# A change to a kernel

A Trainium2 kernel in raw Bass. Each change is traced through the code before it is run; then its result is given, and at the end why.

## The inputs

From the reference program:

~~~python
D_MODEL = 2048
BATCH = 1
SEQ = 256
DEPTH = 1
CHUNK = 64
HEAD_DIM = 128
N_MIX_HEADS = D_MODEL // HEAD_DIM
SB_HEADS = N_MIX_HEADS // 2
RET_HEADS = N_MIX_HEADS - SB_HEADS
SB_WIDTH = SB_HEADS * HEAD_DIM
RET_WIDTH = RET_HEADS * HEAD_DIM
MIX_WIDTH = SB_WIDTH + RET_WIDTH
IN_WIDTH = 3 * SB_WIDTH + 4 * RET_WIDTH
Q_BLOCK = 128
ROPE_THETA = 10000.0
PEER_HEADS = 8
PEER_KEYS = 128
PEER_EXPERTS = PEER_KEYS * PEER_KEYS
PEER_KEY_DIM = 256
PEER_HALF = PEER_KEY_DIM // 2
PEER_TOPK = 16
PEER_TOKEN_BLOCK = 128
LN_EPS = 1e-5
NORM_EPS = 1e-6
DEEPNORM_ALPHA = (2.0 * DEPTH) ** 0.25
DEEPNORM_BETA = (8.0 * DEPTH) ** -0.25
kernel_name = 'hybrid_sb_retention_peer_block'
_drawn_inputs = setup_inputs
def setup_inputs(seed: int = 0) -> dict:
    key = jax.random.key(seed)
    ks = jax.random.split(key, 14)
    f32 = jnp.float32
    def nrm(k, shape, scale):
        return scale * jax.random.normal(k, shape, f32)
    return {
        'x': jax.random.normal(ks[0], (BATCH, SEQ, D_MODEL), f32),
        'w_in': nrm(ks[1], (DEPTH, D_MODEL, IN_WIDTH), D_MODEL ** -0.5),
        'sb_norm_w': 1.0 + nrm(ks[2], (DEPTH, SB_WIDTH), 0.02),
        'ret_norm_w': 1.0 + nrm(ks[3], (DEPTH, RET_WIDTH), 0.02),
        'w_out': nrm(ks[4], (DEPTH, MIX_WIDTH, D_MODEL), DEEPNORM_BETA * MIX_WIDTH ** -0.5),
        'ln1_w': 1.0 + nrm(ks[5], (DEPTH, D_MODEL), 0.02),
        'ln1_b': nrm(ks[6], (DEPTH, D_MODEL), 0.02),
        'w_pq': nrm(ks[7], (DEPTH, D_MODEL, PEER_HEADS * PEER_KEY_DIM), D_MODEL ** -0.5),
        'sub_keys': nrm(ks[8], (DEPTH, PEER_HEADS, 2, PEER_KEYS, PEER_HALF), PEER_HALF ** -0.5),
        'expert_u': nrm(ks[9], (DEPTH, PEER_EXPERTS, D_MODEL), D_MODEL ** -0.5),
        'expert_v': nrm(ks[10], (DEPTH, PEER_EXPERTS, D_MODEL), DEEPNORM_BETA),
        'ln2_w': 1.0 + nrm(ks[11], (DEPTH, D_MODEL), 0.02),
        'ln2_b': nrm(ks[12], (DEPTH, D_MODEL), 0.02),
    }
def setup_inputs(seed=0):
    import zlib
    import numpy as np
    out = dict(_drawn_inputs(seed))
    spreads = {}
    factors = {'ret_norm_w': 3.145, 'ln2_w': 8.46, 'ln2_b': 8.457, 'sb_norm_w': 2.842}
    for name, (base, spread) in spreads.items():
        noise = np.random.default_rng([zlib.crc32(name.encode()), seed]).standard_normal(out[name].shape)
        drawn = base * np.exp(spread * noise) if base else spread * noise
        out[name] = __import__('jax').numpy.asarray(drawn.astype(out[name].dtype))
    for name, factor in factors.items():
        out[name] = (out[name] * factor).astype(out[name].dtype)
    return out
~~~

## The kernel

This version passes the check below. Parts that the changes do not touch are left out, as marked.

~~~python
from contextlib import ExitStack
import numpy as np
import concourse.bass as bass
from concourse import mybir
P = 128
SEQ, D = 256, 2048
TB = SEQ // P
KT = D // P
HD = 128
SBH, RTH = 8, 8
INW = 3 * SBH * HD + 4 * RTH * HD
CHUNK = 64
PH, PKEYS, TOPK = 8, 128, 16
SETS = 2 * PH
EXPERTS = PKEYS * PKEYS
NT = EXPERTS // P
COLS = 512
# ... lines 18 to 26 left out
Q_V = Q_U + NT * 4
RAWS, SPLITS = 4, 4
PAIRS = NT // 2
# ... lines 30 to 39 left out
FULL, PART = 0, 1
HB = P // 2
DENSE = P + HB
OWN = HB // 2
UT = DENSE + OWN
DOT_SLOTS, DOT_AT = 2, 22
DOTS = OWN * PKEYS // P
HI0, LO0, LOD, HID, WCOLS = 0, DENSE, DENSE + P, 2 * DENSE, 2 * DENSE + HB
STEPS = HB
ROW_SLOTS = 3
UNIT, UNITS, RING, AHEAD = 2 * COLS, 4, 12, 8
# ... lines 51 to 58 left out
HELD_AT = NT - HELD
# ... lines 60 to 72 left out
KEPT = (17, 22, 26, 30, 34, 39, 44)
def layer_kernel(nc, x, w_in, sb_norm_w, ret_norm_w, w_out, ln1_w, ln1_b, w_pq, sub_keys,
                 expert_u, expert_v, ln2_w, ln2_b, tables, small_tables, u_tiles, out):
    f32, f32r, u32 = mybir.dt.float32, mybir.dt.float32r, mybir.dt.uint32
    ACT, ALU, AX = mybir.ActivationFunctionType, mybir.AluOpType, mybir.AxisListType
    ctx = ExitStack()
    with ctx:
        base = 16640
        def at(name, shape, dt, offset):
            return nc.alloc_sbuf_tensor_at(name, [P, *shape], dt, offset=offset)
        A_HI, A_LO = base, base + 16384
        RAW, SPL = base + 32768, base + 49152
        KEEP = base + 65536
        W0 = KEEP + 15872
        act_both = at("act_both", [KT, 2, SEQ], f32r, A_HI)
        act_hi, act_lo = act_both[:, :, 0, :], act_both[:, :, 1, :]
        raw = at("raw", [RAWS, 2, COLS], f32, RAW)
        split_hi = at("split_hi", [SPLITS, COLS], f32r, SPL)
        split_lo = at("split_lo", [SPLITS, COLS], f32r, SPL + 8192)
        small = at("small", [2, P], f32, KEEP)
        places = at("places", [TB, P], u32, KEEP + 1024)
        stats = at("stats", [256], f32, KEEP + 4096)
        moments = at("moments", [TB, RTH, 2], f32, W0 + 127616)
# ... lines 96 to 102 stand in the diff
        halves = at("halves", [4, UT], f32, KEEP + 9216)
        dot_rows = at("dot_rows", [DOTS], u32, KEEP + 8192)
        dots = at("dots", [2, DOTS], f32, KEEP + 12800)
        dot_act = at("dot_act", [HB], f32, KEEP + 13056)
        zeros = at("zeros", [4, SEQ], f32, KEEP + 9216)
        wsplit = at("wsplit", [4, WCOLS], f32r, KEEP + 5120)
        wlast = [at(f"wlast{i}", [WCOLS], f32r, KEEP + (1024, 12800)[i]) for i in range(2)]
        wexp = at("wexp", [NT, DENSE], f32, W0)
        v_hi = at("v_hi", [UNITS, UNIT], f32r, SPL)
        v_tiles = [at(f"v_tile{i}", [UNIT], f32, W0 + 98304 + 4096 * i if i < AHEAD else RAW + 4096 * (i - AHEAD))
                   for i in range(RING)]
        v_lo = [at(f"v_lo{i}", [UNIT], f32r, W0 + 98304 + 4096 * i if i < AHEAD else RAW + 4096 * (i - AHEAD))
                for i in range(RING)]
        proj = at("proj", [TB, INW], f32, W0)
        x_nat = at("x_nat", [TB, D], f32, W0 + 57344)
        mixed = at("mixed", [TB, D], f32, W0 + 73728)
        x1_cols = at("x1_cols", [TB, D], f32, W0 + 73728)
        cst = at("cst", [4608], f32, W0 + 90112)
        norm_w = at("norm_w", [D], f32, W0 + 108544)
        qk_t = at("qk_t", [2, 2, SEQ], f32, W0 + 116736)
        z_sb = at("z_sb", [384], f32, W0 + 120832)
        soft_l = at("soft_l", [384], f32, W0 + 122368)
        soft_p = at("soft_p", [384], f32, W0 + 123904)
# ... lines 126 to 135 left out
        keys_t = at("keys_t", [SETS, PKEYS], f32, W0 + 49152)
        keys_nat = at("keys_nat", [SETS, HD], f32, W0 + 90112)
        scores = at("scores", [TB, SETS, PKEYS], f32, W0 + 98304)
        T0 = W0 + 114688
        idx_f = at("idx_f", [TB * PH, 2, TOPK], f32, T0 + 2048)
        best = at("best", [TB * PH, TOPK], f32, T0 + 4096)
        pos_u = at("pos_u", [TB * PH, TOPK], u32, T0 + 5120)
        pos_i = at("pos_i", [2, TB * PH, TOPK], u32, T0 + 8192)
        cand = at("cand", [TOPK, TOPK], f32, T0 + 10240)
        top_v = at("top_v", [2, TOPK], f32, T0 + 11264)
        rest = at("rest", [256], f32, T0 + 11392)
        gsum = at("gsum", [2, TB * PH], f32, T0 + 14464)
        head_s = at("head_s", [2, 2, PKEYS], f32, W0 + 90112)
        head_i = at("head_i", [2, 2, TOPK], u32, W0 + 92160)
        head_b = at("head_b", [2, TOPK], f32, W0 + 92416)
        head_p = at("head_p", [2, TOPK], u32, W0 + 92544)
        row_sum = at("row_sum", [D], f32, A_HI)
        rows = [at(f"rows{i}", [D], f32, (A_HI + 8192, A_HI + 16384, A_HI + 24576)[i]) for i in range(ROW_SLOTS)]
        row_half = at("row_half", [D], f32, A_HI + 16384)
        low_part = at("low_part", [4, COLS], f32, A_HI + 24576)
        low_moved = at("low_moved", [4, COLS], f32, A_HI + 8192)
        ln2w = at("ln2w", [D], f32, W0)
        ln2b = at("ln2b", [D], f32, W0 + 8192)
# ... lines 159 to 166 stand in the diff
        x1_dram = nc.dram_tensor("x1_dram", (P, TB, D), f32, kind="Internal").ap()
        gate_dram = nc.dram_tensor("gate_dram", (P * NT * DENSE, 1), f32, kind="Internal").ap()
        gate_tiles = gate_dram.rearrange("(p n t) a -> p n (t a)", p=P, n=NT)
        act_dram = nc.dram_tensor("act_dram", (P * NT * OWN, 1), f32, kind="Internal").ap()
        gate_runs = gate_dram.rearrange("(p m) a -> p (m a)", p=P)
        act_tiles = act_dram.rearrange("(p n t) a -> p n (t a)", p=P, n=NT)
        ident, iota = small[:, 0, :], small[:, 1, :]
        cos_t = cst[:, 0:256].rearrange("p (b d) -> p b d", b=TB)
        sin_t = cst[:, 256:512].rearrange("p (b d) -> p b d", b=TB)
        decay = cst[:, 512:3584].rearrange("p (h q) -> p h q", h=RTH)
        tri = cst[:, 3584:3712]
        ones = cst[:, 3712:3840]
        causal = cst[:, 3840:4224]
        masked = cst[:, 4224:4608]
        def sem(name):
            return ctx.enter_context(nc.semaphore(name))
        raw_ready = [sem(f"raw_ready{i}") for i in range(RAWS)]
        hi_ready = sem("hi_ready")
        lo_ready = sem("lo_ready")
        split_free = sem("split_free")
        acc_free = sem("acc_free")
        turned = sem("turned")
        turn_hi = sem("turn_hi")
# ... lines 190 to 224 left out
        picked_in, packed_in = sem("picked_in"), sem("packed_in")
# ... lines 226 to 232 left out
        row_in = [sem(f"row_in{i}") for i in range(ROW_SLOTS)]
        row_used, half_moved, own_summed = sem("row_used"), sem("half_moved"), sem("own_summed")
        low_ready, low_out, low_added, own_rows = (
            sem(n) for n in ("low_ready", "low_out", "low_added", "own_rows"))
        low_in = [sem(f"low_in{q}") for q in range(4)]
        shift_ready, last_scaled = sem("shift_ready"), sem("last_scaled")
        y_last = sem("y_last")
        y_ready = sem("y_ready")
        v_chain, a_chain, g_chain = sem("v_chain"), sem("a_chain"), sem("g_chain")
        MEAN, VAR, RSTD, NHALF, SHIFT, BN, TOKEN, PLACE = 0, 16, 48, 80, 112, 160, 240, 242
        class Chain:
            def __init__(self, eng, s):
                self.eng, self.sem, self.n = eng, s, 0
            def step(self, instruction):
                self.n += 1
                instruction.then_inc(self.sem, 1)
                self.eng.wait_ge(self.sem, self.n)
            def add(self, instruction):
                self.n += 1
                instruction.then_inc(self.sem, 1)
        w_in_v = w_in.rearrange("l (k p) n -> (l p) k n", p=P)
        w_out_v = w_out.rearrange("l (k p) n -> (l p) k n", p=P)
# ... lines 255 to 261 stand in the diff
            return f // 2 % 2, (f // 4 * 2 + f % 2) * 4
        def of_unit(u):
            n = u - 2 * HELD_AT
            j, hf = (u // 2, u % 2) if n < 0 else (HELD_AT + n % HELD, n // HELD)
            return v_v[j * P:(j + 1) * P, hf * UNIT:hf * UNIT + UNIT]
        PQ_RAW = Q_PQ // 8 * DMA1
        U_RAW = PQ_RAW + (Q_U - Q_PQ) // 8 * DMA4
        def raw_free_at(k, pair):
            return pair * 8 + (Q_U + 2 * k + 2)
        block = ctx.enter_context(nc.Block())
        @block.sync
        def _(sp):
            def dense(view, first_q, g, wait, col=None, between=None):
                for kk in range(KT // 2):
                    if between:
                        between(kk)
                    if wait or kk >= RAWS:
                        sp.wait_ge(lo_ready, g * KT + first_q + 2 * kk + 2 - 2 * RAWS)
                    sp.dma_start(raw[:, kk % RAWS, :, :],
                                 view[:, 2 * kk:2 * kk + 2, bass.ds(g * COLS if col is None else col, COLS)]
                                 ).then_inc(raw_ready[kk % RAWS], 16)
            def clear_gates(n):
                sp.dma_start(gate_runs[:, bass.ds(n * (4 * SEQ), 4 * SEQ)], zeros[:, :, :].rearrange("p a t -> p (a t)")
# ... lines 285 to 294 left out
            def by_rows(g, wait, between=None):
                for kk in range(KT // 2):
# ... lines 297 to 300 left out
                    sp.dma_start(raw[:, kk % RAWS, :, :], w_pq_v[:, 2 * kk:2 * kk + 2, bass.ds(g * COLS, COLS)]
                                 ).then_inc(raw_ready[kk % RAWS], 16)
            def u_half(i, k):
                sp.dma_start(raw[:, k, :, :].rearrange("p a b -> p (a b)"), u_tiles[bass.ds(i * (RAWS * P) + k * P, P), :]
# ... lines 305 to 318 left out
            with sp.Fori(1, SB_AT) as g:
                piece = bass.ds(g * PIECE - PIECE, PIECE)
# ... lines 321 to 365 left out
            sp.wait_ge(picked_in, 128)
            sp.wait_ge(topk_done, 2)
            sp.wait_ge(x1_out, X1_OUT)
            for g in range(4):
                sp.dma_start(x1_own[OWN * g:OWN * g + OWN, :], x1_dram[P - OWN:P, PART, :]).then_inc(own_in, 16)
            with sp.Fori(DOT_AT - 1, PREFETCH) as i:
                u_pair(i)
            sp.wait_ge(dot_used, 2 * DOTS)
# ... lines 374 to 393 left out
            sp.dma_start(x1_back[HB:P, PART, :], x1_dram[0:HB, PART, :]).then_inc(x1_in, 16)
            sp.dma_start(x1_back[0:HB, PART, :], x1_dram[HB:P, PART, :]).then_inc(x1_in, 16)
# ... lines 396 to 400 left out
            for b, q, ready, count in ((PART, 2, y_last, 1), (PART, 3, y_last, 2), (PART, 0, y_ready, 1),
                                       (PART, 1, y_last, 3), (FULL, 0, y_ready, 2), (FULL, 1, y_ready, 3),
# ... lines 403 to 405 left out
                if b == PART:
# ... lines 407 to 412 left out
        def _(pe):
# ... lines 414 to 450 left out
            def sb_head(it):
                def after(k):
# ... lines 453 to 471 left out
                    if k == AT_VALUES:
                        pe.wait_ge(a_ready, it + 1)
                        pe.wait_ge(o_out, it)
                        v = bass.ds(it * HD + 2 * SBH * HD, HD)
# ... lines 476 to 666 left out
            def value_tile(j, t, first=False):
                pe.wait_ge(w_lo, j + 1)
                for unit in range(2):
                    hi, lo = v_hi[:, (2 * t + unit) % UNITS, :], v_lo[(2 * t + unit) % RING]
                    pe.wait_ge(v_lo_ready, j * 2 + (unit + 1))
                    for q in (2 * unit, 2 * unit + 1):
                        if first:
                            pe.wait_ge(score_free, NT + q - 1)
                        cols = slice(q % 2 * COLS, q % 2 * COLS + COLS)
                        for b in range(TB):
                            last = value_product(wsplit[:, t % 4, :], q, hi[:, cols], lo[:, cols], b, first, False)
# ... lines 678 to 687 left out
            for half in range(2):
                for t in range(HELD):
                    pe.wait_ge(w_lo, HELD_AT + t + 1) if t < 2 else pe.wait_ge(last_w_lo, t - 1)
                    for q in (2 * half, 2 * half + 1):
                        pe.wait_ge(v_lo_ready, HELD_AT * 2 + half * HELD + t + 1)
                        last = held_product(PART, t, q, t == HELD - 1)
# ... lines 694 to 700 left out
        def _(act):
# ... lines 702 to 735 left out
            def to_proj(stride, first):
                def evacuate(g, parity):
                    act.wait_ge(split_free, g * KT + (KT + SPLITS))
                    nc.scalar.activation(proj[:, :, bass.ds(g * (stride * COLS) + first * COLS, COLS)],
# ... lines 740 to 744 left out
            def sb_head(it):
                def after(q):
# ... lines 747 to 765 left out
                    if q == AT_VALUES + 4:
                        act.wait_ge(o_ready, it + 1)
                        nc.scalar.activation(mixed[:, :, bass.ds(it * HD, HD)],
# ... lines 769 to 840 left out
            def stage_set(h, s):
# ... lines 842 to 844 left out
                nc.scalar.activation(head_s[:, s, :, :], sc3[:, bass.ds(h * 2 + s * SETS, 2), :], ACT.Copy
                                     ).then_inc(set_staged, 1)
            def keep_set(h, s):
                n = h + s * PH
                act.wait_ge(ranked, h * 2 + (s + 1))
                nc.scalar.activation(idx_f[:, bass.ds(n, 1), :, :].rearrange("p a c k -> p (a c) k"), head_i[:, s, :, :],
                                     ACT.Copy)
                nc.scalar.activation(best[:, bass.ds(n, 1), :].rearrange("p a k -> p (a k)"), head_b[:, s, :], ACT.Copy)
                nc.scalar.activation(pos_u[:, bass.ds(n, 1), :].rearrange("p a k -> p (a k)"), head_p[:, s, :],
# ... lines 854 to 893 left out
            def gelu(pair, t, bank):
                act.wait_ge(score_free, pair * 2 + (t + 3))
                row = wexp[:, bass.ds(pair * 2 + t, 1), :].rearrange("p a t -> p (a t)")
# ... lines 897 to 899 left out
            def store_act(pair, t, bank):
# ... lines 901 to 903 left out
                nc.scalar.dma_start(act_tiles[:, bass.ds(n, 1), :].rearrange("p a t -> p (a t)"),
# ... lines 905 to 971 left out
            def split_w(pair):
                slot, j = pair % 2 * 2, 2 * pair
                act.wait_ge(applied, pair + 1)
                if pair == 1:
                    for bank in range(4):
                        act.wait_ge(act_out[bank], 16 + 8 * PAIRS)
                    act.wait_ge(score_free, NT + 2)
# ... lines 979 to 1007 left out
            for i in range(2):
                nc.scalar.activation(wlast[i][:, HID:HID + HB], wexp[:, NT - 2 + i, P:DENSE], ACT.Copy)
                nc.scalar.activation(wlast[i][:, HI0:HI0 + DENSE], wexp[:, NT - 2 + i, 0:DENSE], ACT.Copy
# ... lines 1011 to 1021 left out
            def low_to_sbuf(q):
                act.wait_ge(low_ready, q + 1)
                nc.scalar.activation(low_part[0:HB, q, :], ps[0:HB, 4 * PART + q, :], ACT.Copy, scale=1.0 / ALPHA
                                     ).then_inc(low_out, 1)
            def own_to_psum(q):
                act.wait_ge(low_out, q + 1)
                nc.scalar.activation(ps[0:HB, 4 * PART + q, :], row_sum[0:HB, q * COLS:(q + 1) * COLS], ACT.Copy
# ... lines 1029 to 1040 left out
            scaled(PART, 2)
            scaled(PART, 3)
            scaled(PART, 1)
# ... lines 1044 to 1046 left out
        def _(dve):
# ... lines 1048 to 1071 left out
            def sb_head(it):
                def after(q):
# ... lines 1074 to 1076 left out
                    if q == AT_Z + 7:
# ... lines 1078 to 1083 left out
                        vec.tensor_tensor(soft_p[:, :], soft_p[:, :], causal, ALU.mult).then_inc(spm_ready, 1)
# ... lines 1085 to 1087 left out
                    if q == AT_VALUES + 6:
                        dve.wait_ge(o_out, it + 1)
                        for b in range(TB):
                            vec.bn_stats(bn_sb[:, b, bass.ds(it * 6, 6)], mixed[:, b, bass.ds(it * HD, HD)]
# ... lines 1092 to 1101 left out
            def decayed(it):
# ... lines 1103 to 1105 left out
                vec.tensor_tensor(soft_a[:, p, :], ps[:, 5, 0:384], decay[:, it, :], ALU.mult).then_inc(a_ready, 1)
            def sb_variances():
# ... lines 1108 to 1114 left out
                chain.step(vec.tensor_tensor(own, mean, mean, ALU.mult))
                vec.scalar_tensor_tensor(out=own, in0=own, scalar=NORM_EPS, in1=var, op0=ALU.add, op1=ALU.add
                                         ).then_inc(var_ready, 1)
            def sb_norm(b, h):
                dve.wait_ge(rstd_ready, 1)
                r, cols = RSTD + SBH * b + h, slice(h * HD, h * HD + HD)
                vec.scalar_tensor_tensor(out=mixed[:, b, cols], in0=mixed[:, b, cols], scalar=stats[:, r:r + 1],
                                         in1=norm_w[:, cols], op0=ALU.mult, op1=ALU.mult).then_inc(sb_ready, 1)
# ... lines 1123 to 1138 left out
            def norm_step(step):
                b, part = (step // 4, step % 4) if step < TB * 4 else (step - TB * 4, 4)
                if part < 4:
                    if step == 0:
                        dve.wait_ge(rstd_ready, 2)
                    for it in (2 * part, 2 * part + 1):
                        r = RSTD + RTH * b + it
                        chain.add(vec.tensor_scalar(m4[:, b, SBH + it, :], m4[:, b, SBH + it, :],
                                                    moments[:, b, it, 0:1], stats[:, r:r + 1],
                                                    ALU.subtract, ALU.mult))
                else:
# ... lines 1150 to 1152 left out
                    vec.tensor_tensor(mixed[:, b, ret], mixed[:, b, ret], proj[:, b, INW - RTH * HD:INW], ALU.mult
# ... lines 1154 to 1191 left out
            def residual(g, blocks=range(TB)):
# ... lines 1193 to 1200 left out
                chain.step(vec.scalar_tensor_tensor(out=part, in0=part, scalar=ALPHA, in1=ps[:, 2 * s + b0:2 * s + b1, :],
                                                    op0=ALU.mult, op1=ALU.add))
# ... lines 1203 to 1219 left out
            def block_var(b):
                dve.wait_ge(v_chain, chain.n)
                chain.step(vec.bn_aggr(stats[:, MEAN + 2 * b:MEAN + 2 * b + 2], stats[:, BN + 24 * b:BN + 24 * b + 24]))
                vec.tensor_scalar(stats[:, VAR + b:VAR + b + 1], stats[:, MEAN + 2 * b + 1:MEAN + 2 * b + 2], LN_EPS, None,
                                  ALU.add).then_inc(var_ready, 1)
            def center(n, c0, c1):
                blk, cols = n % 2, slice(n // 2 * 1024, n // 2 * 1024 + 1024)
                part = x_piece(x_nat, n)[:, P * c0:P * c1]
                chain.add(vec.scalar_tensor_tensor(out=part, in0=part, scalar=stats[:, MEAN + 2 * blk:MEAN + 2 * blk + 1],
                                                   in1=ln_w[:, cols][:, P * c0:P * c1], op0=ALU.subtract, op1=ALU.mult))
            def to_columns(n, c0, c1):
                blk, cols = n % 2, slice(n // 2 * 1024, n // 2 * 1024 + 1024)
                dve.wait_ge(v_chain, chain.n)
                some = slice(P * c0, P * c1)
                vec.scalar_tensor_tensor(out=x_piece(x1_cols, n)[:, some], in0=x_piece(x_nat, n)[:, some],
                                         scalar=stats[:, RSTD + blk:RSTD + blk + 1], in1=ln_b[:, cols][:, some],
                                         op0=ALU.mult, op1=ALU.add).then_inc(x1_ready, 1)
# ... lines 1237 to 1284 left out
                def add(self, instruction):
                    self.n += 1
                    instruction.then_inc(v_chain, 1)
                    return self.n
# ... lines 1289 to 1296 left out
            def rank_set(lc, h, s, pair=None):
                n = h * 2 + s
                cols = [head_s[:, s, c, :] for c in range(2)]
# ... lines 1300 to 1305 left out
                top = [lc.add(vec.max(top_v[:, c, 0:8], cols[c])) for c in range(2)]
                left = []
                for c in range(2):
                    lc.until(top[c])
                    lc.add(vec.max_index(head_i[:, s, c, 0:8], top_v[:, c, 0:8], cols[c]))
                    left.append(lc.add(vec.match_replace(half_rest[c], top_v[:, c, 0:8], cols[c], LOWEST)))
# ... lines 1312 to 1347 left out
            def dot(j, slot, half):
                cols = slice(half * UNIT, half * UNIT + UNIT)
                part = u_slots[slot][:, cols]
                vec.scalar_tensor_tensor(out=part, in0=part, scalar=1.0, in1=x1_own[:, cols], op0=ALU.mult, op1=ALU.mult,
                                         accum_out=dots[:, half, bass.ds(j, 1)]).then_inc(dot_used, 1)
# ... lines 1353 to 1363 left out
            def softmax_start():
                dve.wait_ge(set_kept, TB * PH + 2)
                chain.step(vec.tensor_tensor(rest[:, 0:P], ident, iota, ALU.mult))
                chain.step(vec.tensor_reduce(stats[:, TOKEN:TOKEN + 1], rest[:, 0:P], AX.X, ALU.add))
                chain.step(vec.tensor_scalar(stats[:, TOKEN + 1:TOKEN + 2], stats[:, TOKEN:TOKEN + 1], float(P), None, ALU.add))
                chain.add(vec.tensor_scalar(stats[HB:HB + OWN, PLACE:PLACE + 1], stats[HB:HB + OWN, TOKEN:TOKEN + 1],
                                            float(HB), None, ALU.subtract))
                chain.add(vec.tensor_scalar(stats[HB + OWN:P, PLACE:PLACE + 1], stats[HB + OWN:P, TOKEN:TOKEN + 1],
                                            float(HB + OWN), None, ALU.subtract))
                chain.step(vec.tensor_copy(gsum[:, 0, :], best[:, :, 0]))
                vec.tensor_tensor(best[:, :, :], best[:, :, :], gsum[:, 0, :].unsqueeze(2)
                                  .to_broadcast([P, TB * PH, TOPK]), ALU.subtract).then_inc(best_ready, 1)
                chain.step(vec.tensor_scalar(pos_i[:, 0, :, :], pos_u[:, :, :], 4, None, ALU.logical_shift_right))
                chain.step(vec.tensor_scalar(pos_i[:, 1, :, :], pos_u[:, :, :], TOPK - 1, None, ALU.bitwise_and))
                chain.step(vec.tensor_copy(ps[:, 6, :],
# ... lines 1379 to 1385 left out
            def decode(lc, m, s):
                pair = m + (SOFT + 2)
                def compare(h):
                    row = ps[:, 6, bass.ds(m * 2 * TOPK + h * TB * PH * TOPK, 2 * TOPK)]
# ... lines 1390 to 1392 left out
                def select(h):
                    o4 = onehot[h].rearrange("p (a k) j -> p a k j", a=2)
                    return lc.add(vec.tensor_tensor(o4, o4, idx_f[:, bass.ds(m * 2, 2), h, :].unsqueeze(2)
                                                    .to_broadcast([P, 2, TOPK, TOPK]), ALU.mult))
                def collect(h):
                    dst = pick_n[:, h, :, :].rearrange("p b k -> p (b k)")
                    return lc.add(vec.tensor_reduce(dst[:, bass.ds(m * 2 * TOPK, 2 * TOPK)], onehot[h], AX.X,
                                                    ALU.add))
                compared = [compare(h) for h in range(2)]
                lc.until(compared[1])
                selected = [select(h) for h in range(2)]
                add_halves(pair - 1, -1, 1 + 2 * s)
                lc.until(selected[1])
                collected = [collect(h) for h in range(2)]
                add_halves(pair - 1, 0, 2 - 2 * s)
                lc.until(collected[1])
            with dve.Fori(0, TB * PH // 4) as i:
                lc = LoopChain(i, c1, 2 * DEC_STEPS)
                for s in range(2):
                    decode(lc, i * 2 + s, s)
                assert lc.n == 2 * DEC_STEPS
            chain.n += TB * PH // 2 * DEC_STEPS
            def softmax_end():
                dve.wait_ge(exp_ready, 1)
                chain.step(vec.tensor_reduce(gsum[:, 0, :], best[:, :, :], AX.X, ALU.add))
                chain.step(vec.reciprocal(gsum[:, 1, :], gsum[:, 0, :]))
                vec.tensor_tensor(pick_n[:, 2, :, :].rearrange("p b (h k) -> p (b h) k", k=TOPK), best[:, :, :],
                                  gsum[:, 1, :].unsqueeze(2).to_broadcast([P, TB * PH, TOPK]), ALU.mult
                                  ).then_inc(topk_done, 1)
# ... lines 1422 to 1443 stand in the diff
            softmax_end()
            places_out()
            add_halves(PAIRS_A - 1, -1, 1)
            dve.wait_ge(lo_ready, Q_U + 8 * PAIRS_A)
            add_halves(PAIRS_A - 1, 0, 2)
            for k in range(2):
                split_u(PAIRS_A, 2 * k)
                split_u(PAIRS_A, 2 * k + 1)
            dve.wait_ge(x1_out, X1_OUT)
            dve.wait_ge(picked_in, 128)
            with dve.Fori(PAIRS_A // 2, DOT_AT // 2) as i:
                for s in range(2):
                    u_pair(i * 2 + s, s)
            dve.wait_ge(own_in, 64)
            with dve.Fori(DOT_AT // 2, (DOT_AT + DOTS) // 2) as i:
                for s in range(2):
                    u_pair(i * 2 + s, s, i * 2 + (s - DOT_AT))
            dve.wait_ge(dot_used, 2 * DOTS)
            vec.tensor_tensor(dots[:, 0, :], dots[:, 0, :], dots[:, 1, :], ALU.add).then_inc(dot_summed, 1)
            with dve.Fori((DOT_AT + DOTS) // 2, PAIRS // 2 - 1) as i:
                for s in range(2):
                    u_pair(i * 2 + s, s)
            u_pair(PAIRS - 2, 0)
            split_two(PAIRS - 1, 1, 2)
            split_two(PAIRS - 1, 1, 3)
            add_halves(PAIRS - 1, 0, 2)
            def split_w(pair):
                slot, j = pair % 2 * 2, 2 * pair
                dve.wait_ge(w_hi, 2 * pair + 2)
                vec.tensor_tensor(wsplit[:, slot:slot + 2, LO0:LO0 + DENSE], wexp[:, j:j + 2, :],
                                  wsplit[:, slot:slot + 2, HI0:HI0 + DENSE].bitcast(f32), ALU.subtract).then_inc(w_lo, 2)
            def split_v(unit):
                dve.wait_ge(v_hi_ready, unit + 1)
                vec.tensor_tensor(v_lo[unit % RING][:, :], v_tiles[unit % RING][:, :],
                                  v_hi[:, unit % UNITS, :].bitcast(f32), ALU.subtract).then_inc(v_lo_ready, 1)
            def weigh_dots():
                dve.wait_ge(dot_in, 64)
                for half in range(2):
                    some = slice(half * HB + OWN, half * HB + HB)
                    vec.tensor_tensor(picked_w[some, :], dot_act[some, :], picked_gate[some, :], ALU.mult
                                      ).then_inc(dot_weighed, 1)
            def weigh(k):
                part = slice(k * W_GROUP, (k + 1) * W_GROUP)
                dve.wait_ge(act_in[k % 2], 16 * W_GROUP * (k // 2 + 1))
                for half in range(2):
                    some = slice(half * HB, half * HB + OWN)
                    vec.tensor_tensor(picked_w[some, part], picked_act[some, part], picked_gate[some, part], ALU.mult
                                      ).then_inc(weight_ready, 1)
# ... lines 1492 to 1498 stand in the diff
                if j == 0:
                    vec.tensor_scalar(row_sum[:, :], row, weight, None, ALU.mult).then_inc(row_used, 1)
                else:
                    dve.wait_ge(row_used, j)
                    vec.scalar_tensor_tensor(out=row_sum[:, :], in0=row, scalar=weight, in1=row_sum[:, :],
                                             op0=ALU.mult, op1=ALU.add).then_inc(row_used, 1)
            split_w(0)
            for unit in range(3):
                split_v(unit)
            add_halves(PAIRS - 1, 1, 3)
            split_v(3)
            done = 0
            for pair in range(1, HELD_AT // 2):
                split_w(pair)
                for n in range(4):
                    split_v(4 * pair + n)
                    if (n == 1 or n == 3 and pair % 12 == 8) and pair > FIRST_STEP and done < STEPS:
                        if done == 0:
                            weigh_dots()
                        add_row(done)
                        done += 1
            assert done == STEPS, done
            for i in range(2):
                dve.wait_ge(last_w_hi, i + 1)
                vec.tensor_tensor(wlast[i][:, LO0:LO0 + DENSE], wexp[:, NT - 2 + i, :],
# ... lines 1524 to 1531 left out
            def summed(b, q):
                if b == PART:
# ... lines 1534 to 1538 left out
                chain.step(vec.scalar_tensor_tensor(out=acc, in0=x1_back[:, b, q * COLS:(q + 1) * COLS], scalar=ALPHA,
                                                    in1=acc, op0=ALU.mult, op1=ALU.add))
                at_q = BN + 24 * b + 6 * q
                chain.add(vec.bn_stats(stats[:, at_q:at_q + 6], acc))
            def end_var(b):
                dve.wait_ge(v_chain, chain.n)
                chain.step(vec.bn_aggr(stats[:, MEAN + 2 * b:MEAN + 2 * b + 2], stats[:, BN + 24 * b:BN + 24 * b + 24]))
                vec.tensor_scalar(stats[:, VAR + b:VAR + b + 1], stats[:, MEAN + 2 * b + 1:MEAN + 2 * b + 2], LN_EPS, None,
                                  ALU.add).then_inc(var_ready, 1)
            def end_shift(b):
                dve.wait_ge(rstd_ready, RSTDS + (1 if b == PART else 2))
                mean = MEAN + 2 * b
                vec.scalar_tensor_tensor(out=stats[:, SHIFT + b:SHIFT + b + 1], in0=stats[:, mean:mean + 1], scalar=-1.0,
                                         in1=stats[:, RSTD + b:RSTD + b + 1], op0=ALU.mult, op1=ALU.mult
                                         ).then_inc(shift_ready, 1)
            def end_norm(b, q):
                acc, cols = ps[:, 4 * b + q, :], slice(q * COLS, (q + 1) * COLS)
                chain.step(vec.scalar_tensor_tensor(out=acc, in0=acc, scalar=stats[:, MEAN + 2 * b:MEAN + 2 * b + 1],
                                                    in1=ln2w[:, cols], op0=ALU.subtract, op1=ALU.mult))
                vec.scalar_tensor_tensor(out=y_out[:, b, cols], in0=acc, scalar=stats[:, RSTD + b:RSTD + b + 1],
                                         in1=ln2b[:, cols], op0=ALU.mult, op1=ALU.add).then_inc(y_ready, 1)
            dve.wait_ge(x1_in, X1_IN)
            dve.wait_ge(ln2_in, 32)
            for q in range(4):
                summed(PART, q)
            end_var(PART)
            summed(FULL, 0)
            end_shift(PART)
# ... lines 1567 to 1569 left out
            end_norm(PART, 0)
# ... lines 1571 to 1574 left out
        def _(pool):
            chain = Chain(pool, g_chain)
            eng = nc.gpsimd
            eng.memset(stats[:, NHALF:NHALF + 32], -0.5).then_inc(halfexp, 1)
            eng.memset(zeros[:, :, :], 0.0).then_inc(zeros_ready, 1)
            eng.memset(scales[:, 0:1], SCALE).then_inc(scales_ready, 1)
            eng.memset(scales[:, 1:2], 1.0).then_inc(scales_ready, 1)
            def stage_head(it):
                pool.wait_ge(qk_turned, it)
                qk = proj[:, :, 0:2 * SBH * HD].rearrange("p b (a c) -> p a b c", a=2)
                eng.tensor_tensor(stage[:, :, :, :], qk[:, :, :, bass.ds(it * HD, HD)],
                                  scales[:, :].unsqueeze(2).unsqueeze(3).to_broadcast([P, 2, TB, HD]), ALU.mult
# ... lines 1587 to 1590 left out
            def rotary(kind, b, g):
# ... lines 1592 to 1595 left out
                chain.add(eng.tensor_tensor(rot[:, 1, :, 0:half], xs[:, :, half:HD],
                                            sin_t[:, b:b + 1, 0:half].to_broadcast([P, RTH, half]), ALU.mult))
                in_tile(g, 6)
                chain.add(eng.tensor_tensor(rot[:, 1, :, half:HD], xs[:, :, 0:half],
                                            sin_t[:, b:b + 1, half:HD].to_broadcast([P, RTH, half]), ALU.mult))
                in_tile(g, 9)
                chain.step(eng.tensor_tensor(rot[:, 0, :, :], xs,
                                             cos_t[:, b:b + 1, :].to_broadcast([P, RTH, HD]), ALU.mult))
                in_tile(g, 13)
                eng.tensor_tensor(xs, rot[:, 0, :, :], rot[:, 1, :, :], ALU.add).then_inc(rot_ready, 1)
# ... lines 1606 to 1621 left out
            def end_affine(b, q, n):
                pool.wait_ge(last_scaled, SHIFTS + n + 1)
                part, cols = y_out[:, b, q * COLS:(q + 1) * COLS], slice(q * COLS, (q + 1) * COLS)
                chain.step(eng.tensor_tensor(part, part, ln2w[:, cols], ALU.mult))
                eng.tensor_tensor(part, part, ln2b[:, cols], ALU.add).then_inc(y_last, 1)
            pool.wait_ge(halfexp, 1)
            for n in range(6):
                pool.wait_ge(var_ready, n + 1)
                first, w = ((0, 16), (0, 16), (0, 1), (1, 1), (PART, 1), (FULL, 1))[n]
                eng.tensor_tensor(stats[:, RSTD + first:RSTD + first + w], stats[:, VAR + first:VAR + first + w],
                                  stats[:, NHALF:NHALF + w], ALU.pow).then_inc(rstd_ready, 1)
                if n == 1:
                    pool.wait_ge(norms_in, 32)
                    for b in range(TB):
# ... lines 1636 to 1638 left out
                        cols = slice(INW - RTH * HD, INW)
                        eng.tensor_tensor(proj[:, b, cols], proj[:, b, cols], norm_w[:, SBH * HD:D], ALU.mult
                                          ).then_inc(gate_weighted, 1)
                if n == 3:
                    def split_lo_u(pair, q):
                        pool.wait_ge(hi_ready, pair * 8 + (Q_U + q + 1))
                        eng.tensor_tensor(split_lo[:, q % SPLITS, :], raw[:, q // 2, q % 2, :],
                                          split_hi[:, q % SPLITS, :].bitcast(f32), ALU.subtract).then_inc(lo_ready, 1)
                    pool.wait_ge(lo_ready, Q_RANK)
                    with pool.Fori(Q_RANK // 8, Q_U // 8) as i:
                        for q in range(8):
                            pool.wait_ge(hi_ready, i * 8 + (q + 1))
                            eng.tensor_tensor(split_lo[:, q % SPLITS, :], raw[:, q // 2, q % 2, :],
# ... lines 1652 to 1656 left out
                            split_lo_u(i, q)
                    per_head = (TOPK, PACKED)
                    def load_u_row(j):
                        if j >= DOT_SLOTS:
                            pool.wait_ge(dot_used, 2 * (j - DOT_SLOTS) + 2)
                        eng.indirect_dma_start(u_slots[j % DOT_SLOTS][:, :], None, u_v,
                                               bass.IndirectOffsetOnAxis(ap=dot_rows[:, j:j + 1], axis=0)
                                               ).then_inc(u_row_in[j % DOT_SLOTS], 16)
                    def rows_at(h, b, k):
                        n = h * sum(per_head) + b * TOPK + k - h * TOPK
                        j = DOT_SLOTS + (n - 24) // 6
                        return j if n >= 24 and n % 6 == 0 and j < DOTS else 0
                    def scatter(h, b):
                        for k in range(h * TOPK, h * TOPK + per_head[b]):
                            eng.indirect_dma_start(gate_dram,
                                                   bass.IndirectOffsetOnAxis(ap=places[:, b, k:k + 1], axis=0),
                                                   pick_n[:, 2, b, k:k + 1], None, compute_op=ALU.add
                                                   ).then_inc(scattered[b], 16)
                            if rows_at(h, b, k):
                                load_u_row(rows_at(h, b, k))
                    pool.wait_ge(places_ready, 1)
                    pool.wait_ge(topk_done, 2)
# ... lines 1679 to 1688 stand in the diff
                    by_head = pick_n[:, 2, PART, :].rearrange("p (h k) -> p h k", h=PH)
                    eng.dma_start(by_head[HB:P, :, 0:PACKED], by_head[0:HB, :, PACKED:TOPK]).then_inc(packed_in, 16)
                    pool.wait_ge(zeroed, 16 * ZEROS)
                    for j in range(DOT_SLOTS):
                        load_u_row(j)
                    for h in range(PH):
                        for b in range(TB):
                            if h:
                                pool.wait_ge(scattered[b], 16 * per_head[b] * h)
                            elif b == PART:
                                pool.wait_ge(packed_in, 32)
                            scatter(h, b)
                    for j in range(DOT_SLOTS + (PH * sum(per_head) - 24) // 6, DOTS):
                        load_u_row(j)
                    for b in range(TB):
                        pool.wait_ge(scattered[b], 16 * per_head[b] * PH)
                    def load_gates(pair):
                        slot = pair % GATE_SLOTS
                        eng.dma_start(gates[slot][:, :, :], gate_tiles[:, 2 * pair:2 * pair + 2, :]).then_inc(gate_in[slot], 16)
                    def apply_gates(pair):
                        slot = pair % GATE_SLOTS
                        pool.wait_ge(gate_in[slot], 16 * (pair // GATE_SLOTS + 1))
                        pool.wait_ge(gelu_done, pair * 2 + 2)
                        part = wexp[:, 2 * pair:2 * pair + 2, :]
                        eng.tensor_tensor(part, part, gates[slot][:, :, :], ALU.mult).then_inc(applied, 1)
                        pool.wait_ge(applied, pair + 1)
                        if pair + GATE_SLOTS < PAIRS:
                            load_gates(pair + GATE_SLOTS)
# ... lines 1717 to 1730 stand in the diff
                    def move_dots():
                        pool.wait_ge(dot_gelu, 1)
                        for g in range(4):
                            to = slice(g // 2 * HB + OWN, g // 2 * HB + P // 2)
                            eng.dma_start(dot_act[to, g % 2 * DOTS:g % 2 * DOTS + DOTS],
                                          dots[OWN * g:OWN * g + OWN, 0, :]).then_inc(dot_in, 16)
                    for slot in range(GATE_SLOTS):
                        load_gates(slot)
                    for pair in range(APPLIED_AHEAD):
                        apply_gates(pair)
                    pool.wait_ge(v_free, 1)
                    for j in range(2):
                        load_row(j)
                    for bank in range(4):
                        pool.wait_ge(act_out[bank], 16 + 8 * PAIRS)
                    for k in range(2):
                        load_acts(k)
                    for j in range(2, ROW_SLOTS):
                        load_row(j)
                    move_dots()
                    acts_landed(0)
                    pair = APPLIED_AHEAD
                    for k in range(1, W_GROUPS):
# ... lines 1754 to 1756 left out
                        for j in range(k * W_GROUP + ROW_SLOTS - W_GROUP, k * W_GROUP + ROW_SLOTS):
# ... lines 1758 to 1763 left out
                    eng.dma_start(row_half[0:HB, :], row_sum[HB:P, :]).then_inc(half_moved, 16)
                    pool.wait_ge(half_moved, 16)
                    eng.tensor_tensor(row_sum[0:HB, :], row_sum[0:HB, :], row_half[0:HB, :], ALU.add).then_inc(own_summed, 1)
                    pool.wait_ge(x1_in, X1_IN)
                    for q in range(4):
                        part = x1_back[HB:P, PART, q * COLS:(q + 1) * COLS]
                        pool.wait_ge(low_in[q], 16)
                        eng.tensor_tensor(part, part, low_moved[HB:P, q, :], ALU.add).then_inc(low_added, 1)
                if n == RSTDS:
                    end_affine(PART, 2, 0)
                    end_affine(PART, 3, 1)
            end_affine(PART, 1, 2)
# ... lines 1776 to 1798 left out
_INS = ["x", "w_in", "sb_norm_w", "ret_norm_w", "w_out", "ln1_w", "ln1_b", "w_pq", "sub_keys",
        "expert_u", "expert_v", "ln2_w", "ln2_b"]
# ... lines 1801 to 1815 left out
~~~

## The check

Each version is built for the chip and then run in the instruction-level simulator with its race detector on. The run must end, and the outputs must be finite and agree with the reference within bounds. A version can fail by a data race, a semaphore race, a deadlock, NaN or inf, wrong values, a read of memory that it has not written, or a refusal by the build. The simulator fills memory that was never written with NaN and refuses most reads of bytes that still belong to an earlier tile.

## Change 1, to the kernel above

~~~diff
--- before.py
+++ after.py
@@ -96,7 +96,7 @@
         soft_a = at("soft_a", [2, 384], f32, KEEP + 5120)
         pick_n = at("pick_n", [3, TB, P], f32, KEEP + 5120)
         gates = [at(f"gates{i}", [2, DENSE], f32, KEEP + (1024, 2560, 13312)[i]) for i in range(GATE_SLOTS)]
-        picked = at("picked", [3, HB], u32, KEEP + 14848)
+        picked = at("picked", [2, HB], u32, KEEP + 14848)
         picked_gate = at("picked_gate", [HB], f32, KEEP + 15616)
         picked_act = at("picked_act", [HB], f32, KEEP + 12544)
         picked_w = at("picked_w", [HB], f32, KEEP + 12288)
@@ -159,8 +159,8 @@
         x1_back = at("x1_back", [TB, D], f32, W0 + 16384)
         y_out = at("y_out", [TB, D], f32, W0 + 65536)
         end_hi = at("end_hi", [HELD, 4, COLS], f32r, W0 + 32768)
-        places_f = at("places_f", [4, P], f32, T0)
-        places_u = at("places_u", [4, P], u32, T0 + 2048)
+        places_f = at("places_f", [3, P], f32, T0)
+        places_u = at("places_u", [3, P], u32, T0 + 2048)
         x1_own = at("x1_own", [D], f32, W0 + 98304 + 8192)
         u_slots = [at(f"u_rows{i}", [D], f32, W0 + 98304 + 16384 + 8192 * i) for i in range(DOT_SLOTS)]
         ps = ctx.enter_context(nc.psum_tensor("ps", [P, 8, COLS], f32))
@@ -255,7 +255,6 @@
         w_pq_v = w_pq.rearrange("l (k p) n -> (l p) k n", p=P)
         u_v = expert_u.rearrange("l e d -> (l e) d")
         v_v = expert_v.rearrange("l e d -> (l e) d")
-        v_halves = expert_v.rearrange("l e (h d) -> (l e h) d", h=2)
         def x_piece(ap, n):
             return ap[:, n % 2, n // 2 * 1024:n // 2 * 1024 + 1024]
         def fill_place(f):
@@ -1422,22 +1421,19 @@
             def places_out():
                 chain.add(vec.scalar_tensor_tensor(out=places_f[HB:P, 0, :], in0=pick_n[HB:P, 0, PART, :], scalar=float(P),
                                                    in1=pick_n[HB:P, 1, PART, :], op0=ALU.mult, op1=ALU.add))
-                chain.step(vec.scalar_tensor_tensor(out=places_f[HB:P, 2, :], in0=pick_n[HB:P, 0, PART, :], scalar=float(OWN),
+                chain.step(vec.scalar_tensor_tensor(out=places_f[HB:P, 1, :], in0=pick_n[HB:P, 0, PART, :], scalar=float(OWN),
                                                     in1=stats[HB:P, PLACE:PLACE + 1].to_broadcast([HB, P]),
                                                     op0=ALU.mult, op1=ALU.add))
                 for b in range(TB):
                     chain.add(vec.scalar_tensor_tensor(
                         out=pick_n[:, 0, b, :], in0=pick_n[:, 0, b, :], scalar=float(DENSE),
                         in1=stats[:, TOKEN + b:TOKEN + b + 1].to_broadcast([P, P]), op0=ALU.mult, op1=ALU.add))
-                chain.step(vec.scalar_tensor_tensor(out=places_f[HB:P, 2, :], in0=pick_n[HB:P, 1, PART, :],
-                                                    scalar=float(NT * OWN), in1=places_f[HB:P, 2, :],
+                chain.step(vec.scalar_tensor_tensor(out=places_f[HB:P, 1, :], in0=pick_n[HB:P, 1, PART, :],
+                                                    scalar=float(NT * OWN), in1=places_f[HB:P, 1, :],
                                                     op0=ALU.mult, op1=ALU.add))
                 chain.step(vec.scalar_tensor_tensor(out=pick_n[:, 1, :, :], in0=pick_n[:, 1, :, :], scalar=float(NT * DENSE),
                                                     in1=pick_n[:, 0, :, :], op0=ALU.mult, op1=ALU.add))
-                chain.add(vec.tensor_copy(places_f[HB:P, 3, :], places_f[HB:P, 0, :]))
-                chain.add(vec.tensor_scalar(places_f[HB:P, 1, :], places_f[HB:P, 0, :], 2.0, 1.0, ALU.mult, ALU.add))
                 dve.wait_ge(v_chain, chain.n)
-                chain.step(vec.tensor_scalar(places_f[HB:P, 0, :], places_f[HB:P, 0, :], 2.0, None, ALU.mult))
                 vec.tensor_copy(places_u[HB:P, :, :], places_f[HB:P, :, :]).then_inc(places_ready, 1)
                 vec.tensor_copy(places[:, :, :], pick_n[:, 1, :, :]).then_inc(topk_done, 1)
             assert SOFT + 1 + TB * PH // 2 == PAIRS_A - 1
@@ -1492,7 +1488,7 @@
             def add_row(j):
                 if j % W_GROUP == 0:
                     weigh(j // W_GROUP)
-                dve.wait_ge(row_in[j % ROW_SLOTS], 32 * (j // ROW_SLOTS + 1))
+                dve.wait_ge(row_in[j % ROW_SLOTS], 16 * (j // ROW_SLOTS + 1))
                 dve.wait_ge(weight_ready, 2 * (j // W_GROUP) + 2)
                 dve.wait_ge(dot_weighed, 2)
                 row, weight = rows[j % ROW_SLOTS][:, :], picked_w[:, j:j + 1]
@@ -1679,10 +1675,10 @@
                     for half in range(2):
                         to, cols = slice(half * HB, half * HB + HB), slice(half * HB, half * HB + HB)
                         eng.dma_start(picked_gate[to, :], pick_n[HB:P, 2, PART, cols]).then_inc(picked_in, 16)
-                        eng.dma_start(picked[to, :, :], places_u[HB:P, 0:3, cols]).then_inc(picked_in, 16)
+                        eng.dma_start(picked[to, :, :], places_u[HB:P, 0:2, cols]).then_inc(picked_in, 16)
                     for g in range(4):
                         eng.dma_start(dot_rows[OWN * g:OWN * g + OWN, :],
-                                      places_u[P - OWN:P, 3, DOTS * g:DOTS * g + DOTS]).then_inc(picked_in, 16)
+                                      places_u[P - OWN:P, 0, DOTS * g:DOTS * g + DOTS]).then_inc(picked_in, 16)
                     by_head = places[:, PART, :].rearrange("p (h k) -> p h k", h=PH)
                     eng.dma_start(by_head[HB:P, :, 0:PACKED], by_head[0:HB, :, PACKED:TOPK]).then_inc(packed_in, 16)
                     pool.wait_ge(picked_in, 128)
@@ -1717,14 +1713,13 @@
                     def load_row(j):
                         if j >= ROW_SLOTS:
                             pool.wait_ge(row_used, j - ROW_SLOTS + 1)
-                        for h in range(2):
-                            eng.indirect_dma_start(rows[j % ROW_SLOTS][:, h * UNIT:h * UNIT + UNIT], None, v_halves,
-                                                   bass.IndirectOffsetOnAxis(ap=picked[:, h, j:j + 1], axis=0)
-                                                   ).then_inc(row_in[j % ROW_SLOTS], 16)
+                        eng.indirect_dma_start(rows[j % ROW_SLOTS][:, :], None, v_v,
+                                               bass.IndirectOffsetOnAxis(ap=picked[:, 0, j:j + 1], axis=0)
+                                               ).then_inc(row_in[j % ROW_SLOTS], 16)
                     def load_acts(k):
                         for j in range(k * W_GROUP, (k + 1) * W_GROUP):
                             eng.indirect_dma_start(picked_act[:, j:j + 1], None, act_dram,
-                                                   bass.IndirectOffsetOnAxis(ap=picked[:, 2, j:j + 1], axis=0)
+                                                   bass.IndirectOffsetOnAxis(ap=picked[:, 1, j:j + 1], axis=0)
                                                    ).then_inc(act_in[k % 2], 16)
                     def acts_landed(k):
                         pool.wait_ge(act_in[k % 2], 16 * W_GROUP * (k // 2 + 1))
~~~

### Trace

1. Hunks in order.
   - `picked` shrinks from [3, HB] to [2, HB] at KEEP + 14848.
   - `places_f` and `places_u` shrink from [4, P] to [3, P] at T0 and T0 + 2048.
   - `v_halves` is deleted.
   - `places_out` drops three instructions (the copy to plane 3, the 2e+1 form, the 2e form), and the activation place moves from plane 2 to plane 1.
   - The `row_in` wait goes from 32 to 16 per use.
   - The `picked` DMA takes planes 0:2, and `dot_rows` takes plane 0.
   - `load_row` issues one full-row gather from `v_v`, and `load_acts` indexes with `picked[:, 1, ...]`.

2. Sizes. `picked` is 2·64·4 = 512 bytes, ending at KEEP + 15360, below `picked_gate` at KEEP + 15616. `places_f` is 1536 bytes, T0 to T0 + 1536. `places_u` is T0 + 2048 to T0 + 3584, inside the 2048 bytes of the old form. Nothing grows, so no new overlap appears.

3. Index values. Plane 0 is now `pick_n[0]*128 + pick_n[1]`, the expert number e, at most 16383. Formerly e was copied to plane 3 for `dot_rows`, while plane 0 became 2e and plane 1 became 2e+1 for half rows. `dot_rows` reads plane 0 and gets e. `load_row` uses e on `v_v`, "(l e) d", with 16384 rows of 2048, so the last row is in bounds. Row 2e and row 2e+1 of the half view are the two halves of row e, so the same 8192 bytes land in `rows[j % ROW_SLOTS][:, :]`.

4. Activation place. Plane 1 first gets `pick_n[0]*32 + PLACE`, then `pick_n[1]*4096 + plane 1`. The largest value is about 127·4096 + 127·32 + partition offset, below 2^24, so fp32 holds it exactly. `picked[:, 1, j]` carries it to `act_dram`, as `picked[:, 2, j]` did.

5. Order inside `places_out`. Could plane 1 be read by its second update before the first has landed? The first update is a `chain.step`, which waits for its own count. The plane 0 write is the `chain.add` just before it, and the count of that step cannot be met without it. The second update is again a `step`, and so is the rewrite of `pick_n[:, 1]`. `dve.wait_ge(v_chain, chain.n)` then precedes the copy to `places_u`. The removed instructions take their own counts with them, because `chain.n` is counted at build. The later printed waits of this chain use `chain.n`, so no printed constant is left too high.

6. Does the copy read only what was written? `vec.tensor_copy(places_u[HB:P, :, :], places_f[HB:P, :, :])` spans three planes, while `places_out` writes planes 0 and 1 only. Plane 2 covers T0 + 1024 to T0 + 1536 on partitions 64 to 127, and no printed line writes it under the name `places_f`. This is a real leftover.

7. What do those bytes hold? T0 is W0 + 114688. `norm_w` starts at W0 + 108544 and is 8192 bytes long, ending at W0 + 116736 = T0 + 2048, so it covers plane 2. Its columns 1792 to 1919 sit there. They belong to the range `norm_w[:, SBH * HD:D]`, which Pool reads on all partitions after `norms_in`. The bytes have therefore been written, with finite weights. A later tensor from the omitted declarations could also have used them; that is not visible.

8. Does the stale plane reach a result? `picked` takes `places_u[HB:P, 0:2, cols]` and `dot_rows` takes `places_u[P - OWN:P, 0, ...]`. Plane 2 of `places_u` has no printed reader, so its converted value cannot become an address. The stores of `places_u` stay within T0 + 3584.

9. Can the stale read be refused? These are fixed-address tensors from `alloc_sbuf_tensor_at`, with names deliberately sharing bytes and no release event between them. A check on written bytes finds `norm_w` there; a check on ownership by name would object. The printed code does not show which applies to such allocations, so this remains a risk.

10. Could the stale read race? The old norm weights were loaded long before, and `sb_norm` on the same Vector engine reads `norm_w` too. Later, `u_slots[0]` starts at T0 and is overwritten by a gather. Pool issues it after `places_ready`, which the copy itself increments, so plane 2 has been read by then.

11. Semaphore counts for the pick DMAs. Two halves give two DMAs each, plus four for `dot_rows`, which makes 8·16 = 128, matching `pool.wait_ge(picked_in, 128)`. The source and destination of the pick DMA are both [64, 2, 64].

12. Row counts. j = 0 uses slot 0 and waits for 16; j = 3 waits for 32 on slot 0; j = 31 uses slot 1 and waits for 16·11 = 176; j = 63 uses slot 0 and waits for 352. Slot 0 takes j = 0, 3, ..., 63, which is 22 gathers, exactly 352. Before reuse, `pool.wait_ge(row_used, j - ROW_SLOTS + 1)` means the old row was consumed, and that consumer had waited for its full 16. So only one gather per semaphore is in flight. The Trainium skill's page on DMA says only the full 16 means all data landed, and warns about two DMAs sharing a semaphore; one per slot avoids that.

13. Legality of the gather. It is issued from GpSimd, which that page requires for indirect DMAs. A [128, 2048] fp32 destination with one row index per partition has the same form as `load_u_row`, which gathers from `u_v` into an 8192-byte slot. No cast takes place. Repeated source rows are reads and do no harm.

14. Left-out places. Lines 1754 to 1763 hold part of the group loop; a hidden `row_in` count there is not visible. The printed consumer in `add_row` is consistent with the producer.

15. Weighing. The indices, counts, order and bounds all close. The riskiest new access is the three-plane copy reading unwritten plane 2 of `places_f`. It closes on value because `norm_w` covers those bytes and only planes 0:2 are used downstream. The remaining doubt is whether a read under a different name is refused. The forecast is a pass, with that read as the main alternative.

Verdict before the run: it passes the check (chance of passing: 66 in 100).

### Result

The version read memory that it had not written, or went out of bounds.

~~~text
RuntimeError: Attempt to read data for sbuf tensor places_f_147 (id: 104) accessed memory that's potentially conflicting with
  - norm_w_105 (line 82, 
~~~

## Trying a fix

Steps 6 and 9 found it: `places_out` writes planes 0 and 1, while the `places_u` copy reads all three of `places_f`; plane 2 still belongs to `norm_w`, the named conflict. The message is cut after "line 82". Two-plane declarations of both tensors supply matching bounds.

~~~diff
--- before.py
+++ after.py
@@ -160,6 +160,6 @@
         y_out = at("y_out", [TB, D], f32, W0 + 65536)
         end_hi = at("end_hi", [HELD, 4, COLS], f32r, W0 + 32768)
-        places_f = at("places_f", [3, P], f32, T0)
-        places_u = at("places_u", [3, P], u32, T0 + 2048)
+        places_f = at("places_f", [2, P], f32, T0)
+        places_u = at("places_u", [2, P], u32, T0 + 2048)
         x1_own = at("x1_own", [D], f32, W0 + 98304 + 8192)
         u_slots = [at(f"u_rows{i}", [D], f32, W0 + 98304 + 16384 + 8192 * i) for i in range(DOT_SLOTS)]
~~~

The copy becomes [64, 2, 128] on both sides, and both source planes are written and waited for. The readers use planes 0:2 and plane 0 of `places_u`, so no index leaves the smaller tensor. Addresses, semaphore counts and gathers are unchanged. The remaining risk is a later fault that this read hid, such as a count of `row_in` in a left-out line; the printed producers and waits agree, so a pass is likely. Chance of passing: 90 in 100.

The patched version passed the check.

The pass confirms that `places_f` and `places_u` at `[2, P]` remove the refused read, and that no further fault showed in the check; the patched version was not run on a chip. It cures the fault: the copy now reads just what `places_out` writes. It adds no wait and gives up nothing of the change. The shape of `places_u` was not tested apart from that of `places_f`. No other printed line needs the same mend.

## Why change 1 failed

The rule comes from the check's statement: the simulator refuses most reads of bytes that still belong to an earlier tensor, whatever values they hold and whether or not a result uses them.

The first kernel had four planes and wrote each: plane 0, plane 1 by the 2.0, 1.0 form, plane 2 as the activation place, plane 3 by the copy from plane 0. That protected the same copy line.

On a chip (not run), the copy would put converted norm weights into plane 2 of `places_u`. No printed line reads that plane, so only the checker objects.

The trace in hindsight. Step 6 found the fault: the copy "spans three planes, while `places_out` writes planes 0 and 1 only". Steps 7 and 8 then asked whether the bytes were finite and used, which bears on the values and not on the check.

Step 9 named the refusal but left it open: "The printed code does not show which applies to such allocations." The check as stated has two separate rules, NaN for memory never written and refusal of most reads of bytes that still belong to an earlier tile. Step 7 had already placed plane 2 inside `norm_w`, and step 6 had found no printed write there under the name `places_f`, so the second rule applied. Step 15 kept that doubt as the main alternative, yet closed the read "on value" and forecast a pass.

The recounts in steps 2, 11 and 12 hold: 1536 bytes for each three-plane tensor, 128 for `picked_in`, 176 and 352 for `row_in`. So does the overlap of `u_slots[0]` with T0 in step 10.

To carry over. When a change drops the writers of some planes of a buffer that overlays an older tensor, count the planes written against those a whole-buffer copy still reads. A leftover plane holding another tensor's finite bytes is refused here even if no result uses it.
